# A change to a kernel

A Trainium2 kernel in raw Bass. Each change is traced through the code before it is run; then its result is given, and at the end why.

## The inputs

From the reference program:

~~~python
D_MODEL = 1024
BATCH = 1
SEQ = 1024
DEPTH = 1
EPS = 1e-6
POOL_WINDOWS = (2, 4, 8, 16)
POOL_GROUP = D_MODEL // 8
POOL_WIDTH = len(POOL_WINDOWS) * POOL_GROUP
DIL_PAIRS = ((128, 1), (512, 4), (2048, 16))
DIL_HEADS_PER_GROUP = 4
DIL_HEADS = len(DIL_PAIRS) * DIL_HEADS_PER_GROUP
DIL_HEAD_DIM = 64
DIL_QKV_WIDTH = DIL_HEADS * DIL_HEAD_DIM
DIL_OUT_WIDTH = DIL_HEADS_PER_GROUP * DIL_HEAD_DIM
REL_BUCKETS = 32
REL_MAX_DIST = 2048
SB_HEADS = 4
SB_HEAD_DIM = 128
SB_WIDTH = SB_HEADS * SB_HEAD_DIM
SB_BLOCK = 128
S5_WIDTH = D_MODEL // 2
S5_CH = 16
S5_GROUPS = S5_WIDTH // S5_CH
S5_STATE = 64
FFN_HIDDEN = ((8 * D_MODEL + 3 * 256 - 1) // (3 * 256)) * 256
N_BRANCHES = 4
IN_WIDTH = POOL_WIDTH + 3 * DIL_QKV_WIDTH + 3 * SB_WIDTH + S5_WIDTH
BRANCH_WIDTHS = (POOL_WIDTH, DIL_OUT_WIDTH, SB_WIDTH, S5_WIDTH)
BRANCH_WIDTH = sum(BRANCH_WIDTHS)
DN_HEAD_DIM = 128
DN_WIDTH = D_MODEL // 2
DN_HEADS = DN_WIDTH // DN_HEAD_DIM
SHORT_CONV = 4
GLA_VAL_DIM = 128
def setup_inputs(seed=0):
    out = dict(first_inputs(seed))
    for name, value in second_inputs(seed + 1).items():
        if name != "x":
            out[name + "_2"] = value
    return out
def setup_inputs(seed=0):
    import zlib
    import numpy as np
    out = dict(_drawn_inputs(seed))
    spreads = {}
    factors = {'pool_scale': 3.018,
     's5_a_re': 200.0,
     's5_a_im': 62.72,
     's5_log_dt': 64.0,
     's5_b_re': 64.0,
     's5_b_im': 64.0,
     's5_c_re': 64.0,
     's5_c_im': 64.0,
     'ffn_norm_g': 2.955}
    for name, (base, spread) in spreads.items():
        noise = np.random.default_rng([zlib.crc32(name.encode()), seed]).standard_normal(out[name].shape)
        drawn = base * np.exp(spread * noise) if base else spread * noise
        out[name] = jnp.asarray(drawn.astype(out[name].dtype))
    for name, factor in factors.items():
        out[name] = (out[name] * factor).astype(out[name].dtype)
    return out
~~~

## The kernel

This version passes the check below. Parts that the changes do not touch are left out, as marked.

~~~python
import math
import numpy as np
import concourse.bass as bass
from concourse import mybir
from concourse.alu_op_type import AluOpType as ALU
F32 = mybir.dt.float32
F32R = mybir.dt.float32r
I32 = mybir.dt.int32
ACT = mybir.ActivationFunctionType
AXX = mybir.AxisListType.X
T = 1024
NEG = -1.0e30
# ... lines 13 to 33 left out
def shape_constants():
# ... lines 35 to 55 left out
    for g, d in enumerate(DILS):
# ... lines 57 to 59 left out
            pen[:, g, dist + 127] = 0.0
    c["hot"] = np.concatenate([hot.reshape(32, 1152), np.zeros((96, 1152), np.float32)])
    c["pen"] = pen.reshape(128, 1152)[0:4]
    blk = np.where(i[:, None] // 64 == i[None, :] // 64, 0.0, NEG).astype(np.float32)
# ... lines 64 to 69 stand in the diff
        for ft in fts:
# ... lines 71 to 77 stand in the diff
            if ft:
                plan.append((f"w_br{b}", ft - 1, 0, kt))
    tiles("w_in", range(34, 38), 8)
    tiles("w_gate", [24], 8)
    tiles("w_glu", [x for i in range(4) for x in (i, i + 4)], 4)
    merge(3, 4)
    tiles("w_in", range(0, 4), 8)
    merge(0, 4)
# ... lines 86 to 94 stand in the diff
    for n in FFN_CUT:
        tiles("w_up", [x for i in range(k0, k0 + n) for x in (i, i + 22)], 8)
        tiles("w_down", range(8), n, k0)
        k0 += n
    tiles("w_in2", [28], 8)
    for hp in range(2):
        for h in (2 * hp, 2 * hp + 1):
            tiles("w_in2", [h, 4 + h, 8 + h, 12 + h], 8)
    for hp in range(2):
        tiles("w_in2", [16 + hp, 18 + hp], 8)
        tiles("w_in2", [20 + 2 * hp, 21 + 2 * hp, 24 + 2 * hp, 25 + 2 * hp], 8)
    tiles("w_o", range(8), 8)
# ... lines 107 to 114 left out
TB = 4 * T
# ... lines 116 to 154 left out
class Signals:
# ... lines 156 to 168 left out
    def give(self, kind, *which):
        return self.count(kind, which, 1)
    def land(self, kind, *which):
        return self.count(kind, which, 16)
# ... lines 173 to 175 left out
    def then_inc(self, *a):
        return self
    def activation(self, *a, **k):
        return self
# ... lines 180 to 183 left out
    def dma_start(self, *a, **k):
        return self
# ... lines 186 to 209 left out
class Engine:
    def __init__(self, e, signals, own):
        self.e, self.signals, self.own, self.n, self.past, self.products = e, signals, own, 0, {}, 0
    def wait_ge(self, kind, *which):
        if (kind, which) == (self.own, (0,)):
            return
        name, value = self.signals.at(kind, which)
        if value > self.past.get(name, 0):
            self.e.wait_ge(self.signals.sems[name], value)
            self.past[name] = value
# ... lines 220 to 225 left out
    def next_product(self, name, ft, k0=0):
# ... lines 227 to 241 left out
    def of(self, name):
        return self.aps[self.place[name]]
def build(nc, A, out, scr, spill, bsc):
    from contextlib import ExitStack
    ctx = ExitStack()
    with ctx:
        sig = Signals(lambda kind: ctx.enter_context(nc.semaphore(kind)))
        give, land = sig.give, sig.land
        named = [0]
        def mem(name, addr, shape, dt=F32):
            named[0] += 1
            h = nc.alloc_sbuf_tensor_at(f"{name}_{named[0]}", list(shape), dt, offset=addr)
            return h[tuple(slice(None) for _ in shape)]
        def tile(name, addr, dt=F32):
            return mem(name, addr, [128, T], dt)
# ... lines 257 to 259 left out
        psum = Pairs(pairs)
# ... lines 261 to 274 left out
        XH = [mem("xhi", base0, [128, 8, T], F32R), mem("xlo", base0 + 8 * TB, [128, 8, T], F32R)]
        heap = base0 + 16 * TB
        y_at = heap + 8 * TB
        work_at = heap + 16 * TB
        Y = [mem("yhi", y_at, [128, 4, T], F32R), mem("ylo", y_at + 4 * TB, [128, 4, T], F32R)]
        merged = mem("merged", heap, [128, 8, T])
# ... lines 281 to 285 left out
        def load_weights(sp, i):
# ... lines 287 to 289 left out
            sp.e.dma_start(raws[i % RING][:, 0:kt, :], A[name][ft, :, k0:k0 + kt, :]).then_inc(*land(f"w_raw{i % RING}", i))
        def weights_hi(act, i):
            kt = PLAN[i][3]
            act.wait_ge(f"w_raw{i % RING}", i)
            if i >= RING:
                act.wait_ge("prod", i - RING)
# ... lines 296 to 301 left out
        def begin_sp(sp, name, ft, k0=0):
            i = sp.next_product(name, ft, k0)
            if 1 <= i and i + 5 < len(PLAN):
                load_weights(sp, i + 5)
            return i
        def begin_act(act, name, ft, k0=0):
            i = act.next_product(name, ft, k0)
            if 1 <= i and i + 2 < len(PLAN):
                weights_hi(act, i + 2)
            return i
        def begin_dve(dve, name, ft, k0=0):
            i = dve.next_product(name, ft, k0)
            if 1 <= i and i + 2 < len(PLAN):
                weights_lo(dve, i + 2)
            return i
        dense = [0, 1, 2]
        def product_steps(pe, ring, name, ft, xs, *until, k0=0, order=None):
            i = pe.next_product(name, ft, k0)
            s, kt = i % RING, PLAN[i][3]
            assert kt == len(xs)
            ps = psum.take(pe, ring, i, *until)
            pe.wait_ge("w_lo", i)
            ins = None
            for at, k in enumerate(order or range(kt)):
                hi, lo, ready = xs[k]
                pe.wait_ge(*ready)
                for n, (w, x) in enumerate(((whis, hi), (whis, lo), (wlos, hi))):
                    for h in range(2):
                        ins = pe.e.matmul(ps[:, h * 512:(h + 1) * 512], w[s][:, k, :], x[:, h * 512:(h + 1) * 512],
                                          start=(at == 0 and n == 0), stop=(at == kt - 1 and n == 2))
                if at == kt - 1:
                    ins.then_inc(*give("prod", i))
                yield
        def product(*args, **kw):
            for _ in product_steps(*args, **kw):
                pass
# ... lines 338 to 357 left out
        def drive(gens):
            gens = list(gens)
            while gens:
                for g in list(gens):
                    try:
                        next(g)
                    except StopIteration:
                        gens.remove(g)
# ... lines 366 to 369 left out
        def input_sp(sp):
            sp.e.dma_start(V, A["vecs"]).then_inc(*land("c_vecs"))
            sp.e.dma_start(ident, A["c_ident"]).then_inc(*land("c_ident"))
            sp.e.dma_start(BC.rearrange("p a b c -> p a (b c)"), A["s5bc"]).then_inc(*land("c_s5bc"))
            sp.e.dma_start(cpos, A["c_tpos"][:, 0:128]).then_inc(*land("c_pos"))
            for k in range(8):
                sp.e.dma_start(X[:, k, :], A["xT"][:, k, :]).then_inc(*land(f"lane{k}", "x"))
# ... lines 377 to 416 left out
        XN = [(XH[0][:, k, :], XH[1][:, k, :], ("xn_lo", k)) for k in range(8)]
# ... lines 418 to 560 left out
        def s5_sp(sp):
            begin_sp(sp, "w_in", 34)
            begin_sp(sp, "w_in", 35)
            sp.e.dma_start(hot, A["c_hot"]).then_inc(*land("c_hot"))
            sp.e.dma_start(pen, A["c_pen"]).then_inc(*land("c_pen"))
            sp.e.dma_start(relb, A["rel_bias"]).then_inc(*land("c_relb"))
            sp.wait_ge("bias_row", 2)
            sp.e.dma_start(bsc, brow).then_inc(*land("bsc"))
            sp.wait_ge("s5_ks", 1, 1)
            sp.wait_ge("s5_mzero")
            for q in range(8):
                sp.e.dma_start(Mk[16 * q:16 * q + 16, :, 16 * q:128], Ks[:, :, 0:128 - 16 * q]).then_inc(*land("s5_mk", q))
# ... lines 573 to 582 left out
        def s5_pe(pe):
            ring = [0, 1]
# ... lines 585 to 655 left out
        def s5_act(act):
            def u_tile(f):
                i = begin_act(act, "w_in", 34 + f)
                act.wait_ge("prod", i)
# ... lines 660 to 668 left out
            for hf in range(2):
# ... lines 670 to 681 left out
                else:
                    i = begin_act(act, "w_gate", 24)
                    act.wait_ge("prod", i)
                    act.e.activation(g_early, psum.of(i), ACT.Sigmoid).then_inc(*give("gate", 3, 0))
# ... lines 686 to 701 left out
            for f in range(4):
                begin_act(act, "w_glu", f)
                i = begin_act(act, "w_glu", f + 4)
                act.wait_ge("prod", i)
                if f >= 2:
                    act.wait_ge("glu", f - 2)
                act.e.activation(sgl[f % 2], psum.of(i), ACT.Sigmoid).then_inc(*give("glu_sig", f))
            for f in range(4):
                act.wait_ge("glu", f)
                hi_of(act, Y[0][:, f, :], U[:, f, :], "ys5_hi", f)
        def s5_dve(dve):
# ... lines 713 to 812 left out
            for f in range(4):
                i = begin_dve(dve, "w_glu", f)
                dve.wait_ge("prod", i)
# ... lines 816 to 820 left out
                dve.e.tensor_tensor(U[:, f, :], U[:, f, :], sgl[f % 2], ALU.mult).then_inc(*give("glu", f))
# ... lines 822 to 826 left out
        COND = {0: cond_tiles(work_at), 2: cond_tiles(work_at), 4: cond_tiles(work_at + 2 * TB)}
        def cond_sp(sp, j0):
            adr, _ = COND[j0]
            def load(i):
                j, k = j0 + i // 8, i % 8
                if i >= 3:
                    sp.wait_ge("ada", j0, i - 3)
                sp.e.dma_start(adr[i % 3], A["w_ada"][k, :, j * T:(j + 1) * T]).then_inc(*land(f"adr{i % 3}", j0, i))
            load(0)
            load(1)
            for i in range(16):
                yield
                if i + 2 < 16:
                    load(i + 2)
                if i % 8 == 7:
                    yield
                    yield
# ... lines 844 to 866 left out
        def cond_pe(pe, j0):
            _, ada = COND[j0]
# ... lines 869 to 879 left out
        SG = {3: [sgl[0], sgl[1]], 0: None, 1: None, 2: None}
        BEFORE = {0: 3, 1: 0, 2: 1}
        KT = {3: 4, 0: 4, 1: 2, 2: 4}
        def gate_buffer(b, ft):
            if b == 3:
                return g_early if ft == 0 else SG[3][(ft - 1) % 2]
# ... lines 886 to 892 stand in the diff
                if ft < 7:
                    gate(ft + 1)
                if ft == 0 and branch:
                    branch(pe)
                next(beside, None)
                product(pe, dense, f"w_br{b}", ft, ys, ("merged", 3, ft) if b == 3 else ("br", b, ft))
                next(beside, None)
                next(beside, None)
            for _ in beside:
# ... lines 902 to 907 stand in the diff
                    act.wait_ge("merged", b, ft - 2)
                else:
                    act.wait_ge(*clear)
                act.e.activation(gate_buffer(b, ft), psum.of(i), ACT.Sigmoid).then_inc(*give("gate", b, ft))
            if b != 3:
                gate(0)
            for ft in range(8):
                if ft < 7:
                    gate(ft + 1)
                if ft == 0 and branch:
                    branch(act)
                begin_act(act, f"w_br{b}", ft)
                if done:
# ... lines 921 to 927 stand in the diff
                if ft < 7:
                    gate(ft + 1)
                if ft == 0 and branch:
                    branch(dve)
                next(beside, None)
# ... lines 933 to 939 stand in the diff
                    dve.e.tensor_tensor(g, psum.of(i), g, ALU.mult).then_inc(*give("br", b, ft))
                    dve.wait_ge("br", b, ft)
                    dve.wait_ge("merged", BEFORE[b], ft)
                    dve.e.tensor_tensor(merged[:, ft, :], merged[:, ft, :], g, ALU.add).then_inc(*give("merged", b, ft))
                next(beside, None)
                next(beside, None)
                if done:
# ... lines 947 to 958 stand in the diff
                begin_sp(sp, f"w_br{b}", ft)
                next(beside, None)
# ... lines 961 to 966 stand in the diff
        psets = [[mem("pool", work_at + 2304 + (3 * a + b) * 4160, [128, PADW + T]) for b in range(3)] for a in range(2)]
        pool_top = work_at + 2304 + 6 * 4160
        SG[0] = [tile("sg", pool_top + n * TB) for n in range(2)]
        YPOOL = [(Y[0][:, f, :], Y[1][:, f, :], ("yp_lo", f)) for f in range(4)]
        def window_tiles(g):
            u, s, s2 = psets[g % 2]
            src, dst = u, s
            for _ in range(g + 1):
                src, dst = dst, (s2 if dst is s else s)
            return u, s, s2, src, dst
        def pool_sp(sp):
            sp.wait_ge("merged", 3, 7)
            sp.wait_ge("mod", 1)
            sp.e.dma_start(cnt, A["c_cnt"]).then_inc(*land("c_cnt"))
            sp.e.dma_start(pw, A["pool_w"]).then_inc(*land("c_pw"))
# ... lines 982 to 997 left out
        def pool_act(act):
            act.wait_ge("merged", 3, 7)
            act.wait_ge("mod", 1)
            for g in range(4):
                i = begin_act(act, "w_in", g)
                act.wait_ge("prod", i)
# ... lines 1004 to 1014 left out
        def pool_dve(dve):
            dve.wait_ge("merged", 3, 7)
# ... lines 1017 to 1020 left out
            for g in range(4):
                w = 2 << g
                begin_dve(dve, "w_in", g)
                u, s, s2, _, _ = window_tiles(g)
# ... lines 1025 to 1029 left out
                while step < w:
                    if step > 1:
                        dve.wait_ge(*dve.last)
                    dve.e.tensor_tensor(dst[:, PADW:], src[:, PADW:], src[:, PADW - step:PADW + T - step], ALU.add).then_inc(*dve.step())
# ... lines 1034 to 1047 left out
        def pool_rest_sp(sp):
            sp.wait_ge("yp_lo", 3)
        blkm = mem("blk", y_at, [128, 128])
        dbias = mem("dbias", y_at + 512, [128, 4, 256])
# ... lines 1052 to 1057 stand in the diff
        dstat = [mem("dstat", y_at + 66048 + 64 * n, [128, 8]) for n in range(3)]
        dO = [mem("dO", y_at + 66240 + 1088 * n, [128, 264]) for n in range(4)]
        def dil_width(g, blk):
            full = (g == 0 and blk > 0) or (g == 1 and blk % 2 == 1)
# ... lines 1062 to 1073 left out
        def dil_sp(sp):
            sp.wait_ge("merged", 0, 7)
            sp.wait_ge("mod", 3)
            sp.e.dma_start(blkm, A["c_blk"]).then_inc(*land("c_blk"))
            def queries(g):
                for ft in (4 + 2 * g, 5 + 2 * g):
                    begin_sp(sp, "w_in", ft)
                    for _ in range(8):
                        yield
            for g in range(3):
# ... lines 1084 to 1086 left out
                for n, h in enumerate(HN_):
                    src = bass.AP(tensor=bsc.tensor, offset=bsc.offset + (h * 3 + g) * 384, ap=[[1, 128], [1, 256]])
                    sp.e.dma_start(dbias[:, n, :], src).then_inc(*land(f"dbias{n}", g))
                if g == 0:
# ... lines 1091 to 1097 stand in the diff
                        next(side, None)
                    if i >= 3:
                        u = 8 * g + i - 3
                        sp.wait_ge("dil_oc", u)
                        sp.wait_ge("dil_e", u, 3)
                        for x, (to, of) in enumerate(dil_stores(g, i - 3)):
                            sp.e.dma_start(to, of).then_inc(*land(f"dil_st{u % 4}{x}", u))
                for _ in side:
                    pass
        def dil_pe(pe):
            side_ring, s_ring, t_ring, o_ring = [0], [3], [1], [2]
            def queries(ring, g):
                for n, ft in enumerate((4 + 2 * g, 5 + 2 * g)):
                    yield from product_steps(pe, ring, "w_in", ft, XN, ("dil_q", g, n))
# ... lines 1112 to 1134 left out
            def outs(g, blk):
# ... lines 1136 to 1141 left out
                for n, h in enumerate(HN_):
# ... lines 1143 to 1145 left out
                ins.then_inc(*give("dil_o", u))
            for g in range(3):
                if g == 0:
                    drive([queries(dense, 0)])
                for n in range(2):
                    product(pe, dense, "w_in", 10 + 2 * g + n, XN, ("dil_k", g, n))
                for n in range(2):
                    product(pe, dense, "w_in", 16 + 2 * g + n, XN, ("dil_v", g, n))
# ... lines 1154 to 1160 stand in the diff
                        next(side, None)
                    if i < 8:
                        scores(g, i)
# ... lines 1164 to 1167 left out
                for _ in side:
                    pass
        def dil_act(act):
            def queries(g):
                for n, ft in enumerate((4 + 2 * g, 5 + 2 * g)):
                    i = begin_act(act, "w_in", ft)
                    for _ in range(7):
                        yield
                    act.wait_ge("prod", i)
                    if g == 2:
                        act.wait_ge("dil_o", 7)
                    act.e.copy(Qs[g % 2][:, n, :].rearrange("p (r l) -> p l r", r=DILS[g]),
                               psum.of(i).rearrange("p (l r) -> p l r", r=DILS[g])).then_inc(*give("dil_q", g, n))
                    yield
# ... lines 1182 to 1191 left out
            def values(g, blk):
# ... lines 1193 to 1196 left out
                if u >= 2:
                    act.wait_ge("dil_o", u - 2)
                act.e.copy(dP[u % 2][:, :, 0:nk, :], tv[:, :, 0:nk, :]).then_inc(*give("dil_p", u))
            act.wait_ge("merged", 0, 7)
            act.wait_ge("mod", 3)
            for g in range(3):
                if g == 0:
                    drive([queries(0)])
                for n in range(4):
                    i = begin_act(act, "w_in", (10, 11, 16, 17)[n] + 2 * g)
                    act.wait_ge("prod", i)
                    if g:
# ... lines 1209 to 1215 stand in the diff
                        next(side, None)
                    if i < 8:
                        scores(g, i)
                    if 0 <= i - 2 < 8:
# ... lines 1220 to 1225 stand in the diff
                    begin_dve(dve, "w_in", ft)
                    for _ in range(8):
                        yield
# ... lines 1229 to 1253 left out
            def outs(g, blk):
                u = 8 * g + blk
                dve.wait_ge("dil_o", u)
                dve.e.tensor_copy(dO[u % 4][:, 0:256], psum.of(f"dilo{u}")[:, 0:256]).then_inc(*give("dil_oc", u))
            dve.wait_ge("ada_mm", 3)
            for g in range(3):
                if g == 0:
                    drive([queries(0)])
                for ft in (10 + 2 * g, 11 + 2 * g):
                    begin_dve(dve, "w_in", ft)
                for n in range(2):
                    begin_dve(dve, "w_in", 16 + 2 * g + n)
                    dve.wait_ge("dil_vT", g, n)
# ... lines 1267 to 1273 stand in the diff
                        next(side, None)
                    if i < 8:
                        scores(g, i)
                    if 0 <= i - 3 < 8:
                        outs(g, i - 3)
                for _ in side:
                    pass
        dR = mem("dR", work_at + 2 * TB, [128, 3, 8, 264])
        dM = mem("dM", work_at + 2 * TB + 25344, [128, 8, 4])
        dE = mem("dE", work_at + 2 * TB + 25472, [128, 3, 8, 4])
        dD = mem("dD", work_at + 2 * TB + 25856, [128, 8, 4])
        dD2 = mem("dD2", work_at + 2 * TB + 25984, [128, 8, 4])
        dyc = tile("dyc", work_at + 2 * TB + 26112)
        SG[1] = [tile("sg", work_at + n * TB) for n in range(2)]
        sb_first = [tile("sbfirst", y_at + n * TB) for n in (3, 7, 2)]
        YDIL = [(Y[0][:, f, :], Y[1][:, f, :], ("yd_lo", f)) for f in range(2)]
        def combine_sp(sp):
            for u in range(20, 24):
                dil_stored(sp, u)
            sp.wait_ge("dil_o", 23)
            for g in range(3):
                sp.e.dma_start(dR[:, g, :, :], scr[g].rearrange("(a p) c -> p a c", p=128)).then_inc(*land(f"dR{g}"))
# ... lines 1296 to 1307 left out
        def combine_act(act):
# ... lines 1309 to 1311 left out
            for n, ft in enumerate((22, 26, 30)):
                i = begin_act(act, "w_in", ft)
                act.wait_ge("prod", i)
# ... lines 1315 to 1318 left out
        def combine_dve(dve):
# ... lines 1320 to 1347 left out
            for ft in (22, 26, 30):
                begin_dve(dve, "w_in", ft)
            for f in range(2):
                dve.wait_ge("yd_t", f)
                if f:
                    dve.wait_ge("yd_lo", 0)
# ... lines 1354 to 1364 stand in the diff
        sbwk = [(mem("sbt1", x, [128, 512]), mem("sbt2", y, [128, 512]), mem("sbhi", x, [128, 512], F32R), mem("sblo", y, [128, 512], F32R))
                for x, y in wk_at]
        sbacc = mem("sbacc", work_at + 38912, [128, 512])
        YSB = [(Y[0][:, h, :], Y[1][:, h, :], ("ysb_lo", h, 1)) for h in range(4)]
# ... lines 1369 to 1379 left out
        def sb_sp(sp):
            sp.wait_ge("merged", 1, 7)
            sp.wait_ge("mod", 5)
            sp.e.dma_start(negU, A["c_negU"]).then_inc(*land("c_negU"))
# ... lines 1384 to 1389 stand in the diff
                kb, cs = u["kb"], u["cs"]
                qT, kT = sb_qk[u["h"] % 2]
                z = bank.take(pe, zring, f"sbz{u['n']}", ("sb_w" if u["first"] else "sb_z", u["n"]))
# ... lines 1393 to 1398 left out
            def weights(u):
                cs, n = u["cs"], u["n"]
                _, _, hi, lo = sbwk[n % 5]
# ... lines 1402 to 1407 left out
                if u["kb"] > 0:
                    c = bank.take(pe, col, f"sbc{n}", ("sb_acc", n, 1))
                    pe.e.matmul(c[:, cs], rO, hi[:, cs], start=True, stop=False)
                    pe.e.matmul(c[:, cs], rO, lo[:, cs], start=False, stop=True).then_inc(*give("sb_e", n, 1))
# ... lines 1412 to 1419 left out
            def qkv(h):
                yield from product_steps(pe, ring, "w_in", 22 + h, XN, ("sb_q", h))
                yield from product_steps(pe, ring, "w_in", 26 + h, XN, ("sb_k", h))
                yield from product_steps(pe, ring, "w_in", 30 + h, XN, ("sb_v", h))
            for p in range(2, 8):
                bank.read_by[p] = [x for x in psum.read_by.get(p // 2, ())]
            for h in range(4):
# ... lines 1427 to 1433 stand in the diff
                    if i > 0:
                        next(side, None)
                        next(side, None)
# ... lines 1437 to 1442 left out
                for _ in side:
# ... lines 1444 to 1446 left out
        def sb_act(act):
# ... lines 1448 to 1458 left out
            def parts(u):
                cs, n = u["cs"], u["n"]
                _, t2, hi, _ = sbwk[n % 5]
# ... lines 1462 to 1478 left out
            def qkv(h):
                for name, ft, fn in (("sb_q", 22, None), ("sb_k", 26, None), ("sb_v", 30, None)):
                    i = begin_act(act, "w_in", ft + h)
                    for _ in range(7):
                        yield
                    if name == "sb_q":
                        act.wait_ge("prod", i)
                        if h >= 2:
                            act.wait_ge("sb_o", 12 * (h - 1) - 1)
                        act.e.mul(sb_qk[h % 2][0], psum.of(i), 128.0 ** -0.5).then_inc(*give("sb_q", h))
                    if name == "sb_v":
                        act.wait_ge("prod", i)
                        act.wait_ge("sb_vt", h - 1)
                        act.e.copy(sbv, psum.of(i)).then_inc(*give("sb_v", h))
                    yield
            act.wait_ge("merged", 1, 7)
            act.wait_ge("mod", 5)
            act.wait_ge("c_negU")
            act.e.copy(rU, negU).then_inc(*give("sb_ones", 0))
            act.wait_ge("sb_mo")
# ... lines 1499 to 1505 stand in the diff
                    if i > 0:
                        next(side, None)
                        next(side, None)
# ... lines 1509 to 1534 left out
        def sb_dve(dve):
# ... lines 1536 to 1540 left out
            def parts(u):
                cs, n = u["cs"], u["n"]
                _, t2, hi, lo = sbwk[n % 5]
# ... lines 1544 to 1563 left out
            def values(u):
                if u["kb"] == 0:
# ... lines 1566 to 1568 left out
                    lo_of(dve, Y[1][:, h, qs], bank.of(f"sbo{h}{qc}"), Y[0][:, h, qs], "ysb_lo", h, qc)
            def qkv(h):
                for name, ft in (("sb_q", 22), ("sb_k", 26), ("sb_v", 30)):
                    i = begin_dve(dve, "w_in", ft + h)
                    for _ in range(7):
                        yield
                    if name == "sb_k":
                        dve.wait_ge("prod", i)
                        if h >= 2:
# ... lines 1578 to 1590 stand in the diff
                    if i > 0:
                        next(side, None)
                        next(side, None)
                    if i < n:
# ... lines 1595 to 1597 left out
                    if 0 <= i - 2 < n:
                        weights(units[i - 2])
                    if 0 <= i - 3 < n:
                        values(units[i - 3])
                for _ in side:
                    pass
        SG[2] = [tile("sg", work_at + n * TB) for n in range(2)]
# ... lines 1605 to 1615 stand in the diff
        X2 = merged
        xls = [tile("xl", base0 + (8 * n + 7) * TB) for n in range(2)]
        sq_acc = tile("sqacc", work_at)
        sq_tmp = tile("sqtmp", work_at + TB)
        HN = [(XH[0][:, k, :], XH[1][:, k, :], ("hn_lo", k)) for k in range(8)]
        def out_sp(sp):
            for ft in range(8):
                sp.wait_ge("prod", OUT0 - 1)
                if ft >= 2:
                    sp.wait_ge("x2", ft - 2)
                sp.e.dma_start(xls[ft % 2], A["xT"][:, ft, :]).then_inc(*land(f"lane{ft % 2}", "x", ft))
# ... lines 1627 to 1630 left out
        def out_act(act):
            for k in range(4, 8):
                act.wait_ge("merged", 2, k)
                act.wait_ge("prod", OUT0 - 1)
# ... lines 1635 to 1642 left out
        def out_dve(dve):
# ... lines 1644 to 1650 left out
            for ft in range(8):
                i = begin_dve(dve, "w_out", ft)
                dve.wait_ge("prod", i)
# ... lines 1654 to 1670 left out
        FH, FSG, _, FUV = ffn_tiles(y_at + TB, False)
# ... lines 1672 to 1696 left out
        def ffn1_act(act):
            for c, k0, n in PARTS:
                for i in range(k0, k0 + n):
# ... lines 1700 to 1709 left out
                    if c:
                        act.wait_ge("prod", DOWN_END[c - 1])
# ... lines 1712 to 1725 left out
        def ffn1_dve(dve, before_root):
            for c, k0, n in PARTS:
                for i in range(k0, k0 + n):
# ... lines 1729 to 1735 left out
                    dve.wait_ge("prod", j)
# ... lines 1737 to 1740 left out
                    dve.wait_ge("prod", j)
# ... lines 1742 to 1747 left out
                for ft in range(8):
                    j = begin_dve(dve, "w_down", ft, k0)
                    dve.wait_ge("prod", j)
# ... lines 1751 to 1777 left out
        def ffn2_act(act):
            for c, k0, n in PARTS:
                for i in range(k0, k0 + n):
                    for v in range(2):
                        j = begin_act(act, "w_up2", 22 * v + i)
                        act.wait_ge("prod", j)
# ... lines 1784 to 1789 left out
                    if c:
                        act.wait_ge("prod", DOWN2_END[c - 1])
# ... lines 1792 to 1794 left out
        def ffn2_dve(dve):
            for v in range(2):
                dve.e.memset(GSG[v][:, 0:FPAD], 0.0).then_inc(*give("f2_zero", v))
            for c, k0, n in PARTS:
                for i in range(k0, k0 + n):
                    u = GUV[i % 2]
                    for v in range(2):
# ... lines 1802 to 1809 left out
                        dve.e.scalar_tensor_tensor(dst, raw[:, 1:T + 1], w[1], dst, ALU.mult, ALU.add).then_inc(*dve.step())
                        dve.wait_ge(*dve.last)
                        dve.e.scalar_tensor_tensor(dst, raw[:, 0:T], w[0], dst, ALU.mult, ALU.add).then_inc(*give("f2_conv", v, i))
# ... lines 1813 to 1819 left out
                for ft in range(8):
                    j = begin_dve(dve, "w_down2", ft, k0)
                    dve.wait_ge("prod", j)
# ... lines 1823 to 1834 left out
        COMB = [[comb[:, 32 * n + 8 * j:32 * n + 8 * j + 8] for j in range(4)] for n in range(2)]
# ... lines 1836 to 1889 left out
        def mean_dve(dve, ln, mu):
            dve.wait_ge(f"{ln}_s")
            dve.e.tensor_scalar(mu, psum.of(f"{ln}_s"), 1.0 / T, None, ALU.mult).then_inc(*give(f"{ln}_mu"))
# ... lines 1893 to 1964 left out
        def proj_sp(sp):
            begin_sp(sp, "w_in2", 28)
            sp.wait_ge("ln0_lo", 7)
            for name, dst in (("upper", upper), ("mS", mS), ("mT", mT), ("lev", lev), ("mG", mG)):
                sp.e.dma_start(dst, A["c_" + name]).then_inc(*land("c_" + name))
            sp.e.dma_start(g2, A["gate2"]).then_inc(*land("c_g2"))
            puts = iter(range(8))
            def project(ft):
                begin_sp(sp, "w_in2", ft)
                for _ in range(4):
                    k = next(puts, None)
                    if k is not None:
                        sp.wait_ge("put", k)
                        sp.e.dma_start(spill[:, k, :], X2[:, k, :]).then_inc(*land(f"lane{k}", "spill"))
            def away(ft):
                project(ft)
                sp.wait_ge("z_out", ft)
                sp.e.dma_start(spill[:, 8 + SLOT[ft], :], work_tile("z", ft)).then_inc(*land(f"away{SLOT[ft]}", 0))
# ... lines 1983 to 1994 left out
        def proj_pe(pe):
# ... lines 1996 to 2002 left out
            def gates():
# ... lines 2004 to 2042 left out
        def proj_act(act):
            later = []
            puts = iter(range(8))
            def put():
                _, _, ga, ba = COMB[0]
# ... lines 2048 to 2058 left out
            def gates():
                act.wait_ge("abt", 1)
                act.e.activation(beta, abt[:, :, 4:8], ACT.Sigmoid).then_inc(*give("beta"))
# ... lines 2062 to 2078 left out
            def conv(ft):
                i = begin_act(act, "w_in2", ft)
                work_free(act, "raw", ft)
                act.wait_ge("prod", i)
# ... lines 2083 to 2095 left out
            def away(ft):
                i = begin_act(act, "w_in2", ft)
                work_free(act, "z", ft)
                act.wait_ge("prod", i)
# ... lines 2100 to 2105 left out
            act.wait_ge("prod", i)
# ... lines 2107 to 2115 left out
            for hp in range(2):
                for ft in (16 + hp, 18 + hp):
# ... lines 2118 to 2121 left out
                    act.wait_ge("prod", i)
                    for k in range(8):
                        act.wait_ge(f"lane{k}", "spill")
                    act.e.mul(gq0 if ft == 16 else gk0, psum.of(i), 0.125 if ft == 16 else 1.0).then_inc(*give("gqk", ft))
                    projected()
                for ft in (20 + 2 * hp, 21 + 2 * hp):
                    i = begin_act(act, "w_in2", ft)
                    work_free(act, "v", ft)
                    act.wait_ge("prod", i)
# ... lines 2131 to 2134 left out
        def proj_dve(dve):
# ... lines 2136 to 2141 left out
            def gates():
# ... lines 2143 to 2181 left out
            def token(ft):
                dve.wait_ge("tok", ft)
                if ft < 16:
                    if ft == 8:
                        for k in range(8):
                            dve.wait_ge(f"lane{k}", "spill")
# ... lines 2188 to 2301 left out
        def prep_dve(dve, b, wb, before):
            Mm, Tm, Yy, Ml = wb
            Zb, ATb = Z[:, b, :], AT[:, b, :]
            if before is None:
                dve.wait_ge("prod", O0 - 1)
# ... lines 2307 to 2367 left out
        def delta_pe(pe):
            for p in range(4):
                bank.read_by[2 * p] = bank.read_by[2 * p + 1] = psum.read_by.get(p, ())
            ring = list(range(8))
            for r in range(2):
                drive([prep_pe(pe, ring, b, WB[n]) for n, b in enumerate(ROUNDS[r])])
            ring, o_ring = [0, 1, 2, 3], [4, 5, 6, 7]
# ... lines 2375 to 2524 left out
        def gla_sp(sp):
            sp.wait_ge("rc_o", 7, 3)
            sp.e.dma_start(scanm, A["c_scanm"]).then_inc(*land("c_scanm"))
            for h in range(4):
                sp.wait_ge(f"away{h}", 0)
                sp.e.dma_start(zD[h], spill[:, 8 + h, :]).then_inc(*land(f"away{h}", "back"))
            for x, (dst, s) in enumerate(((GQ[1], 8), (GK[1], 9))):
                sp.wait_ge(f"away{s}", 0)
                sp.e.dma_start(dst, spill[:, 8 + s, :]).then_inc(*land(f"away{s}", "back"))
            for hp in range(2):
                for hh in range(2):
# ... lines 2536 to 2538 left out
                    sp.e.dma_start(NORM[f][1], spill[:, 8 + f, :]).then_inc(*land(f"away{f}", "back"))
# ... lines 2540 to 2667 left out
        def o_sp(sp):
# ... lines 2669 to 2671 left out
            for k in range(8):
                sp.e.dma_start(X1[:, k, :], spill[:, k, :]).then_inc(*land(f"lane{k}", "back"))
# ... lines 2674 to 2685 left out
        def o_dve(dve):
# ... lines 2687 to 2689 left out
            for ft in range(8):
                i = begin_dve(dve, "w_o", ft)
                dve.wait_ge("prod", i)
# ... lines 2693 to 2702 left out
        def ln1_act(act):
# ... lines 2704 to 2708 left out
            _, _, ga, ba = COMB[1]
# ... lines 2710 to 2737 left out
        def ln2_sp(sp):
            for k in range(8):
                sp.wait_ge("xo", k)
                sp.e.dma_start(out[:, k, :], X1[:, k, :]).then_inc(*land(f"lane{k}", "out"))
            for k in range(8):
                sp.wait_ge(f"lane{k}", "out")
        def tensor(pe):
# ... lines 2745 to 2758 left out
            drive([gla_pe(pe, 0), gla_pe(pe, 1), norms(pe, norm_pe)])
# ... lines 2760 to 2763 left out
        def scalar(act):
            input_act(act)
            s5_act(act)
            merge_act(act, 3, ("glu", 3))
            pool_act(act)
            merge_act(act, 0, ("merged", 3, 7), branch=lambda e: pool_mix_act(e, 3))
# ... lines 2770 to 2776 stand in the diff
            proj_act(act)
            delta_act(act)
            act.e.preload_act_table_set("natural_log_exp_and_others")
            drive([gla_act(act, 0), gla_act(act, 1), norms(act, norm_act)])
# ... lines 2781 to 2784 left out
        def vector(dve):
            input_dve(dve)
            s5_dve(dve)
            merge_dve(dve, 3, beside=cond_dve(dve, 0))
            pool_dve(dve)
            merge_dve(dve, 0, branch=lambda e: pool_mix_dve(e, 3), beside=cond_dve(dve, 2))
# ... lines 2791 to 2797 stand in the diff
            ln0_dve(dve)
            proj_dve(dve)
            delta_dve(dve)
            drive([gla_dve(dve, 0), gla_dve(dve, 1), norms(dve, norm_dve)])
# ... lines 2802 to 2805 left out
        def gpsimd(pool):
            s5_pool(pool)
            sb_pool(pool)
# ... lines 2809 to 2821 stand in the diff
            gla_sp(sp)
            o_sp(sp)
            ffn2_sp(sp)
# ... lines 2825 to 2829 left out
        psum.read_by, psum.place = {}, {}
        bank.read_by, bank.place = {}, {}
        dense[:] = [0, 1, 2]
# ... lines 2833 to 2885 left out
def kernel(**inputs):
    import concourse.bacc as bacc
    from concourse.bass_utils import run_bass_kernel_spmd
    arrays = layouts(inputs)
    nc = bacc.Bacc("TRN2", target_bir_lowering=False, num_devices=1)
# ... lines 2891 to 2897 stand in the diff
    o = r.results[0]["out_0"]
    return np.ascontiguousarray(o.transpose(1, 0, 2).reshape(1024, T).T).reshape(1, T, 1024)
~~~

## The check

Each version is built for the chip and then run in the instruction-level simulator with its race detector on. The run must end, and the outputs must be finite and agree with the reference within bounds. A version can fail by a data race, a semaphore race, a deadlock, NaN or inf, wrong values, a read of memory that it has not written, or a refusal by the build. The simulator fills memory that was never written with NaN and refuses most reads of bytes that still belong to an earlier tile. The race detector takes semaphore waits and drains, with what follows from them, as order. Queue order serves between TensorE's matmuls and transposes, except in the row-tile case below; on another engine it does not order a compute instruction's write after an earlier compute instruction's read, whatever the distance. It also counts as data races, when nothing orders them, two engines on one PSUM bank and 32-partition quadrant, reads included; two matmuls from different row tiles of one tiling mode into one bank and quadrant; and two Pool instructions in which different Q7 cores both read or both write the same 16 partitions, the cores being counted from each operand's start partition. A wait on an engine's compute instruction covers its earlier compute instructions. Most reads of SBUF or PSUM bytes last written under another tensor's name are refused, padding included.

## Change 1, to the kernel above

~~~diff
--- before.py
+++ after.py
@@ -64,6 +64,10 @@
     c["blk"] = blk
     return {k: np.ascontiguousarray(v) for k, v in c.items()}
 CONST_SHAPES = {k: v.shape for k, v in shape_constants().items()}
+EARLY_DIL = ((1, 2), (1, 4))
+EARLY_SB = ((2, 2), (2, 4), (2, 0))
+RESIDENT = ((2, 0),)
+EARLY = EARLY_DIL + EARLY_SB
 def weight_plan():
     plan = []
     def tiles(name, fts, kt, k0=0):
@@ -71,7 +75,7 @@
             plan.append((name, ft, k0, kt))
     def merge(b, kt, beside=()):
         for ft in range(9):
-            if ft < 8 and (b, ft) != (3, 0):
+            if ft < 8 and (b, ft) != (3, 0) and (b, ft) not in EARLY:
                 plan.append(("w_gate", b * 8 + ft, 0, 8))
             if ft == 1:
                 plan.extend(("w_in", x, 0, 8) for x in beside)
@@ -86,9 +90,11 @@
     tiles("w_in", [4, 5], 8)
     for g in range(3):
         tiles("w_in", [10 + 2 * g, 11 + 2 * g, 16 + 2 * g, 17 + 2 * g] + ([6 + 2 * g, 7 + 2 * g] if g < 2 else []), 8)
+    tiles("w_gate", [8 * b + ft for b, ft in EARLY_DIL], 8)
     merge(1, 2, (22, 26, 30))
     for h in range(1, 4):
         tiles("w_in", [22 + h, 26 + h, 30 + h], 8)
+    tiles("w_gate", [8 * b + ft for b, ft in EARLY_SB], 8)
     merge(2, 4)
     tiles("w_out", range(8), 8)
     k0 = 0
@@ -886,7 +892,8 @@
             return SG[b][ft % 2]
         def merge_pe(pe, b, ys, branch=None, beside=iter(())):
             def gate(ft):
-                product(pe, dense, "w_gate", b * 8 + ft, XN, ("gate", b, ft))
+                if (b, ft) not in EARLY:
+                    product(pe, dense, "w_gate", b * 8 + ft, XN, ("gate", b, ft))
             if b != 3:
                 gate(0)
             for ft in range(8):
@@ -902,6 +909,8 @@
                 pass
         def merge_act(act, b, clear, branch=None, done=None):
             def gate(ft):
+                if (b, ft) in EARLY:
+                    return
                 i = begin_act(act, "w_gate", b * 8 + ft)
                 act.wait_ge("prod", i)
                 if ft - 2 >= (1 if b == 3 else 0):
@@ -921,7 +930,8 @@
                     done(act, ft)
         def merge_dve(dve, b, branch=None, beside=iter(()), done=None):
             def gate(ft):
-                begin_dve(dve, "w_gate", b * 8 + ft)
+                if (b, ft) not in EARLY:
+                    begin_dve(dve, "w_gate", b * 8 + ft)
             if b != 3:
                 gate(0)
             for ft in range(8):
@@ -933,7 +943,7 @@
                 i = begin_dve(dve, f"w_br{b}", ft)
                 g = gate_buffer(b, ft)
                 dve.wait_ge("prod", i)
-                dve.wait_ge("gate", b, ft)
+                dve.wait_ge("gate_in" if (b, ft) in EARLY and (b, ft) not in RESIDENT else "gate", b, ft)
                 if b == 3:
                     dve.e.tensor_tensor(merged[:, ft, :], psum.of(i), g, ALU.mult).then_inc(*give("merged", b, ft))
                 else:
@@ -947,12 +957,22 @@
                     done(dve, ft)
             for _ in beside:
                 pass
-        def merge_sp(sp, b, branch=None, beside=iter(())):
+        def merge_sp(sp, b, clear, branch=None, beside=iter(())):
+            def gate(ft):
+                if (b, ft) not in EARLY:
+                    begin_sp(sp, "w_gate", b * 8 + ft)
+                elif (b, ft) not in RESIDENT:
+                    if ft - 2 >= (1 if b == 3 else 0):
+                        sp.wait_ge("merged", b, ft - 2)
+                    else:
+                        sp.wait_ge(*clear)
+                    sp.wait_ge("gate_out", b, ft)
+                    sp.e.dma_start(gate_buffer(b, ft), spill[:, 18 + 8 * b + ft, :]).then_inc(*land("gate_in", b, ft))
             if b != 3:
-                begin_sp(sp, "w_gate", b * 8)
+                gate(0)
             for ft in range(8):
                 if ft < 7:
-                    begin_sp(sp, "w_gate", b * 8 + ft + 1)
+                    gate(ft + 1)
                 if ft == 0 and branch:
                     branch(sp)
                 next(beside, None)
@@ -961,6 +981,31 @@
                 next(beside, None)
             for _ in beside:
                 pass
+        def early_pe(pe, ring, gates):
+            for b, ft in gates:
+                yield from product_steps(pe, ring, "w_gate", 8 * b + ft, XN, ("gate", b, ft))
+        def early_act(act, gates, into, clear):
+            for n, (b, ft) in enumerate(gates):
+                i = begin_act(act, "w_gate", 8 * b + ft)
+                for _ in range(7):
+                    yield
+                act.wait_ge("prod", i)
+                act.wait_ge("gate_out", *gates[n - 1]) if n else act.wait_ge(*clear)
+                act.e.activation(into, psum.of(i), ACT.Sigmoid).then_inc(*give("gate", b, ft))
+                yield
+        def early_dve(dve, gates):
+            for b, ft in gates:
+                begin_dve(dve, "w_gate", 8 * b + ft)
+                for _ in range(8):
+                    yield
+        def early_sp(sp, gates, into):
+            for b, ft in gates:
+                begin_sp(sp, "w_gate", 8 * b + ft)
+                for _ in range(8):
+                    yield
+                if (b, ft) not in RESIDENT:
+                    sp.wait_ge("gate", b, ft)
+                    sp.e.dma_start(spill[:, 18 + 8 * b + ft, :], into).then_inc(*land("gate_out", b, ft))
         PADW = 16
         cnt = mem("cnt", work_at, [128, 64])
         pw = mem("pw", work_at + 256, [128, 4, 128])
@@ -1052,6 +1097,7 @@
         Qs = [mem("Qs", y_at + 4608 + n * 8192, [128, 2, T]) for n in range(2)]
         K2 = mem("K2", y_at + 20992, [128, 2, T])
         Vf = mem("Vf", y_at + 29184, [128, 2, T])
+        dil_gate = tile("dgate", y_at + 29184)
         Vt = mem("Vt", y_at + 37376, [128, 8, 256])
         dS = [mem("dS", y_at + 45568 + n * TB, [128, 4, 256]) for n in range(3)]
         dP = [mem("dP", y_at + 57856 + n * TB, [128, 4, 2, 128]) for n in range(2)]
@@ -1091,7 +1137,7 @@
                     drive([queries(0)])
                 for ft in (10 + 2 * g, 11 + 2 * g, 16 + 2 * g, 17 + 2 * g):
                     begin_sp(sp, "w_in", ft)
-                side = queries(g + 1) if g < 2 else iter(())
+                side = queries(g + 1) if g < 2 else early_sp(sp, EARLY_DIL, dil_gate)
                 for i in range(11):
                     if i > 1:
                         next(side, None)
@@ -1154,7 +1200,7 @@
                     ps = psum.take(pe, dense, f"dilv{g}{n}", ("dil_vt", g, n))
                     pe.wait_ge("dil_v", g, n)
                     transposed(pe, ps, Vf[:, n, :], 8, "dil_vT", g, n)
-                side = queries(side_ring, g + 1) if g < 2 else iter(())
+                side = queries(side_ring, g + 1) if g < 2 else early_pe(pe, side_ring, EARLY_DIL)
                 for i in range(11):
                     if i > 1:
                         next(side, None)
@@ -1209,7 +1255,7 @@
                         act.wait_ge("dil_o", 8 * g - 1)
                     o = (K2 if n < 2 else Vf)[:, n % 2, :].rearrange("p (r l) -> p l r", r=DILS[g])
                     act.e.copy(o, psum.of(i).rearrange("p (l r) -> p l r", r=DILS[g])).then_inc(*give("dil_k" if n < 2 else "dil_v", g, n % 2))
-                side = queries(g + 1) if g < 2 else iter(())
+                side = queries(g + 1) if g < 2 else early_act(act, EARLY_DIL, dil_gate, ("dil_vT", 2, 1))
                 for i in range(11):
                     if i > 1:
                         next(side, None)
@@ -1220,6 +1266,7 @@
                         values(g, i - 2)
                 for _ in side:
                     pass
+            act.wait_ge("gate_out", *EARLY_DIL[-1])
         def dil_dve(dve):
             def queries(g):
                 for ft in (4 + 2 * g, 5 + 2 * g):
@@ -1267,7 +1314,7 @@
                     if g:
                         dve.wait_ge("dil_o", 8 * g - 1)
                     dve.e.tensor_copy(Vt[:, :, 128 * n:128 * n + 128], psum.of(f"dilv{g}{n}").rearrange("p (b f) -> p b f", b=8)).then_inc(*give("dil_vt", g, n))
-                side = queries(g + 1) if g < 2 else iter(())
+                side = queries(g + 1) if g < 2 else early_dve(dve, EARLY_DIL)
                 for i in range(11):
                     if i > 1:
                         next(side, None)
@@ -1354,11 +1401,11 @@
                 dve.e.tensor_copy(dyc, psum.of(f"yd{f}")).then_inc(*give("yd_c", f))
                 dve.wait_ge("yd_hi", f)
                 lo_of(dve, Y[1][:, f, :], dyc, Y[0][:, f, :], "yd_lo", f)
-        negU = mem("negU", work_at, [128, 128])
-        negO = mem("negO", work_at + 512, [128, 128])
-        rU = mem("rU", work_at + 1024, [128, 128], F32R)
-        rO = mem("rO", work_at + 1536, [128, 128], F32R)
-        sbv = tile("sbv", work_at + 2048)
+        sbv = tile("sbv", work_at)
+        negU = mem("negU", work_at + TB, [128, 128])
+        negO = mem("negO", work_at + TB + 512, [128, 128])
+        rU = mem("rU", work_at + TB + 1024, [128, 128], F32R)
+        rO = mem("rO", work_at + TB + 1536, [128, 128], F32R)
         sb_qk = [sb_first[0:2], [tile("sbqk", work_at + 6144 + n * TB) for n in range(2)]]
         sbVt = mem("sbVt", work_at + 14336, [128, 8, 128])
         wk_at = [(work_at + 18432 + 4096 * n, work_at + 18432 + 4096 * n + 2048) for n in range(5)]
@@ -1384,6 +1431,7 @@
             for h in range(1, 4):
                 for ft in (22 + h, 26 + h, 30 + h):
                     begin_sp(sp, "w_in", ft)
+            drive([early_sp(sp, EARLY_SB, sbv)])
         def sb_pe(pe):
             ring, zring, col, oring = [0], [2, 3, 4], [5], [6, 7]
             def scores(u):
@@ -1427,7 +1475,7 @@
                 ps = psum.take(pe, ring, f"sbvt{h}", ("sb_vt", h))
                 pe.wait_ge("sb_v", h) if h else pe.wait_ge("sb_q0", 2)
                 transposed(pe, ps, sbv if h else sb_first[2], 8, "sb_vT", h)
-                side = qkv(h + 1) if h < 3 else iter(())
+                side = qkv(h + 1) if h < 3 else early_pe(pe, ring, EARLY_SB)
                 units = SBU[h]
                 n = len(units)
                 for i in range(n + 3):
@@ -1499,7 +1547,7 @@
             act.e.copy(rO, negO).then_inc(*give("sb_ones", 1))
             act.e.preload_act_table_set("natural_log_exp_and_others")
             for h in range(4):
-                side = qkv(h + 1) if h < 3 else iter(())
+                side = qkv(h + 1) if h < 3 else early_act(act, EARLY_SB, sbv, ("sb_vT", 3))
                 units = SBU[h]
                 n = len(units)
                 for i in range(n + 3):
@@ -1578,13 +1626,14 @@
                             dve.wait_ge("sb_o", 12 * (h - 1) - 1)
                         dve.e.tensor_copy(sb_qk[h % 2][1], psum.of(i)).then_inc(*give("sb_k", h))
                     yield
+            dve.wait_ge("merged", 1, 7)
             dve.e.memset(negO, -1.0).then_inc(*give("sb_mo"))
             for h in range(4):
                 dve.wait_ge("sb_vT", h)
                 if h:
                     dve.wait_ge("sb_o", 12 * h - 1)
                 dve.e.tensor_copy(sbVt.rearrange("p a b -> p (a b)"), psum.of(f"sbvt{h}")).then_inc(*give("sb_vt", h))
-                side = qkv(h + 1) if h < 3 else iter(())
+                side = qkv(h + 1) if h < 3 else early_dve(dve, EARLY_SB)
                 units = SBU[h]
                 n = len(units)
                 for i in range(n + 3):
@@ -1605,11 +1654,11 @@
         WX = [mem("wxhi", work_at + 2 * TB, [128, 4, T], F32R), mem("wxlo", work_at + 6 * TB, [128, 4, T], F32R)]
         OUT0 = PLAN.index(("w_out", 0, 0, 8))
         MX = [((WX, Y)[k // 4][0][:, k % 4, :], (WX, Y)[k // 4][1][:, k % 4, :], ("mx_lo", k)) for k in range(8)]
-        def early_act(act, ft):
+        def merged_hi(act, ft):
             if ft < 4:
                 act.wait_ge("merged", 2, ft)
                 hi_of(act, MX[ft][0], merged[:, ft, :], "mx_hi", ft)
-        def early_dve(dve, ft):
+        def merged_lo(dve, ft):
             if ft < 4:
                 dve.wait_ge("mx_hi", ft)
                 lo_of(dve, MX[ft][1], merged[:, ft, :], MX[ft][0], "mx_lo", ft)
@@ -2770,7 +2819,7 @@
             dil_act(act)
             merge_act(act, 1, ("dil_o", 23), branch=combine_act)
             sb_act(act)
-            merge_act(act, 2, ("ysb_lo", 3, 1), done=early_act)
+            merge_act(act, 2, ("ysb_lo", 3, 1), done=merged_hi)
             out_act(act)
             ffn1_act(act)
             ln0_act(act)
@@ -2791,7 +2840,7 @@
             dil_dve(dve)
             merge_dve(dve, 1, branch=combine_dve, beside=cond_dve(dve, 4))
             sb_dve(dve)
-            merge_dve(dve, 2, done=early_dve)
+            merge_dve(dve, 2, done=merged_lo)
             last_square = out_dve(dve)
             ffn1_dve(dve, last_square)
             comb_dve(dve)
@@ -2809,13 +2858,13 @@
         def sync(sp):
             input_sp(sp)
             s5_sp(sp)
-            merge_sp(sp, 3, beside=cond_sp(sp, 0))
+            merge_sp(sp, 3, ("glu", 3), beside=cond_sp(sp, 0))
             pool_sp(sp)
-            merge_sp(sp, 0, branch=pool_rest_sp, beside=cond_sp(sp, 2))
+            merge_sp(sp, 0, ("merged", 3, 7), branch=pool_rest_sp, beside=cond_sp(sp, 2))
             dil_sp(sp)
-            merge_sp(sp, 1, branch=combine_sp, beside=cond_sp(sp, 4))
+            merge_sp(sp, 1, ("dil_o", 23), branch=combine_sp, beside=cond_sp(sp, 4))
             sb_sp(sp)
-            merge_sp(sp, 2)
+            merge_sp(sp, 2, ("ysb_lo", 3, 1))
             out_sp(sp)
             ffn1_sp(sp)
             proj_sp(sp)
@@ -2891,7 +2940,7 @@
     A = {k: nc.dram_tensor("in_" + k, v.shape, F32, kind="ExternalInput").ap() for k, v in arrays.items()}
     out = nc.dram_tensor("out_0", (128, 8, T), F32, kind="ExternalOutput").ap()
     scr = nc.dram_tensor("scr", (3, T, 264), F32, kind="Internal").ap()
-    spill = nc.dram_tensor("spill", (128, 18, T), F32, kind="Internal").ap()
+    spill = nc.dram_tensor("spill", (128, 50, T), F32, kind="Internal").ap()
     bsc = nc.dram_tensor("bsc", (4, 3, 384), F32, kind="Internal").ap()
     build(nc, A, out, scr, spill, bsc)
     r = run_bass_kernel_spmd(nc, [{"in_" + k: v for k, v in arrays.items()}], core_ids=[0])
~~~

### Trace

1. Hunks in order.
- Constants: `EARLY_DIL` (1,2),(1,4); `EARLY_SB` (2,2),(2,4),(2,0); `RESIDENT` (2,0).
- `weight_plan`: these gates leave `merge` and stand before `merge(1, ...)` and `merge(2, 4)`.
- `merge_pe/act/dve`: `gate` skips early gates; DVE waits `gate_in` for the four spilled ones.
- `merge_sp`: new `clear`; DMA from `spill[:, 18+8b+ft]` into `gate_buffer`, signal `gate_in`.
- New `early_pe/act/dve/sp`; signals `gate`, `gate_out`.
- `dil_gate` at `y_at + 29184`, over `Vf`.
- `dil_sp/pe/act/dve`: side work for g = 2; closing wait in `dil_act`.
- `sbv` moves to `work_at`; `negU`, `negO`, `rU`, `rO` move behind it.
- `sb_sp/pe/act/dve`: side work for h = 3; new `merged` wait before the memset.
- Renames to `merged_hi/lo`; `clear` arguments; `spill` grows from 18 to 50 rows.

2. Plan order. Dilated part: ..., w_in 14, 15, 20, 21, then w_gate 10, 12, then w_gate 8, 9, w_in 22, 26, 30, w_br1 0, w_gate 11 is preceded by w_br1 1. By `merge`: ft=0 gate 8; ft=1 gate 9, beside, br 0; ft=2 br 1; ft=3 gate 11, br 2. Engine loop: gate(0); ft=0 gate(1), branch, br 0; ft=1 gate(2) skipped, br 1; ft=2 gate(3), br 2. These agree, so gate 11 follows br 1 and precedes br 2. For b=2: early w_gate 18, 20, 16, then gate 17, br 0. `gate(0)` is skipped on all four engines. Order matches.

3. Spill rows. 18+8+2 = 28, 30, 36, 38, all below 50 and above the old rows 0..17. Each is written by `early_sp` (`gate_out`) and read after `sp.wait_ge("gate_out", b, ft)`. DMA runs SBUF to DRAM and back in fp32 from SP; the sigmoid reads PSUM on ScalarE. All operands are legal.

4. `dil_gate` against `Vf`. `Vf` spans 29184..37376, `dil_gate` 29184..33280, that is `Vf[:, 0]`. Its readers are the transposes signalling `dil_vT`; the first sigmoid waits `("dil_vT", 2, 1)`, which covers n=0. The second waits `gate_out (1,2)`, so the store has read the tile. `Vf` is not read after g=2 in the printed lines. With `y_at = heap + 8 TB`, `work_at = y_at + 32768`, so `dil_gate` runs 512 bytes into `SG[1][0]`. Hence the closing `act.wait_ge("gate_out", 1, 4)` before `merge_act` writes gate (1,0) there. The lower part lies in `Y[1][:, 3]` (28672..32768), which is `sb_first[1]` (n=7), written in `combine_act`; the copy lines are left out, but the function runs on ScalarE after that wait. Closed.

5. Do semaphores mix? `land("gate_out", b, ft)` uses one kind for five... four stores: (1,2), (1,4), (2,2), (2,4), values 16, 32, 48, 64 if one semaphore serves a kind. The Trainium skill, "DMA: Bandwidth & Descriptors", warns that two DMAs in flight on one semaphore can meet a wait early. Store n+1 waits `gate`, whose sigmoid waited on store n at its full count, so only one is in flight. For `gate_in`: load (1,4) waits `merged (1,2)`, which DVE gives after waiting `gate_in (1,2)`. Load (2,2) waits `merged (2,0)`, after all of merge 1; load (2,4) waits `merged (2,2)`. Serial as well. The `gate` kind is given by ScalarE only, in program order. The body of `count` is left out.

6. Reload into `SG[b][0]`. Load (1,2) at ft=1 waits `merged (1,0)`, the last read of that buffer. Load (1,4) waits `merged (1,2)`. ScalarE's gate (1,6) waits `merged (1,4)`, which follows the landing of (1,4). DVE writes `g` in place after `gate_in`. The `clear` branch in `merge_sp` is never taken, since ft-2 is 0 or 2. b=2 is the same chain.

7. PSUM ring [0] in the side work. `early_pe` takes the pair with release `("gate", b, ft)`. Gate (1,4) takes pair 0 after sigmoid (1,2). Later takes in the dense ring wait on `gate (1,4)`. For h=3 ring [0] holds `sbvt3`, released by `sb_vt 3`, then three gate products in turn.

8. Deadlock in the dilated loop? `early_sp` yields 8 times, then waits `gate (1,2)` on its ninth step. The loop steps from i=2; at one step per trip that is i=10, at two i=6 (a left-out line decides). ScalarE issues the sigmoid on its eighth step, the same position as the query copy in passing code; it needs `prod` and `dil_vT`, neither behind SP's later stores. The second sigmoid is ScalarE's sixteenth step and waits the store from SP's ninth step. Before that step SP waits `dil_oc` and `dil_e` of u = 16+i-3 from earlier trips, which ScalarE and PE issue before their sixteenth step. Weight loads run five products ahead, so w_gate 10 and 12 were loaded during w_in 14..21. No cycle.

9. Deadlock in `sb_sp`? SP begins w_gate 18, waits `gate (2,2)`, stores, begins 20, waits, stores, begins 16. Weights for 18, 20, 16 were issued at the begins of w_in 25, 29, 33 or earlier. ScalarE's begin of w_gate 16 (index i) runs `weights_hi(i+2)`, loaded at SP's begin of i-3, before any blocking wait. In `merge_sp`, of the weight loads the wait on `merged (b,0)` precedes only those five products ahead; br 0 is already loaded. No cycle.

10. New layout of the stick-breaking tiles. `sbv` 0..4096, `negU` 4096..4608, `negO` ..5120, `rU` ..5632, `rO` ..6144, where `sb_qk[1]` begins. Total unchanged. The small tiles now lie in `SG[1][1]` (4096..8192), last read by `merged (1,7)`. SP and ScalarE wait `merged (1,7)`. The memset of `negO` previously lay in `SG[1][0]`; now its neighbour on DVE is the add reading `g` for ft=7, and the new `dve.wait_ge("merged", 1, 7)` orders it. `sbv` over `SG[1][0]` is written by ScalarE after the same wait. `SG[2][1]` over `rU`, `rO` is first written by gate (2,1) after `clear = ("ysb_lo", 3, 1)`, as ft-2 < 0. The first early sigmoid into `sbv` waits `sb_vT 3`, the last transpose of it.

11. Who writes gate (2,0)? `early_act` runs `act.e.activation(into, psum.of(i), ACT.Sigmoid)` with `into = sbv`, after `gate_out (2,4)`; `early_sp` skips the store for it. The reader is `merge_dve`: `g = gate_buffer(2, 0)` returns `SG[2][0]`, from `SG[2] = [tile("sg", work_at + n * TB) ...]`. `mem` allocates a new tensor each call, `f"{name}_{named[0]}"`, so `sbv_N` and `sg_M` share bytes work_at..+4096 under two names. Is anything written under `SG[2][0]` before the first read? `merge_act.gate(0)` returns at once because (2,0) is in `EARLY`; `merge_sp.gate(0)` does nothing because it is in `RESIDENT`. Then `dve.e.tensor_tensor(g, psum.of(i), g, ALU.mult)` for b=2, ft=0 reads `g`. The wait `("gate", 2, 0)` orders it and the values are right, but the bytes were last written under `sbv`. The check refuses most reads of bytes last written under another tensor's name. The diff does not alias `SG[2][0]` to `sbv`, and `return SG[b][ft % 2]` is unchanged. This occurs on every schedule.

12. Remaining places. The renames avoid a clash with the new `early_act` and `early_dve`, and both call sites follow. Sigmoids inside the exp/ln loop need another table set; the Trainium skill, "ScalarE: Activation LUTs", states the compiler puts a load before each activation needing one, which costs time only.

13. Weighing. Plan order, spill rows, semaphores, PSUM and waits close on quoted lines, and no race precedes merge 2. The read of `SG[2][0]` at b=2, ft=0 takes bytes owned by `sbv`, certain on every schedule. The forecast is a refused read of another tile's data.

Verdict before the run: it reads memory that it has not written, or goes out of bounds (chance of passing: 6 in 100).

### Result

The version read memory that it had not written, or went out of bounds.

~~~text
RuntimeError: Attempt to read data for sbuf tensor sg_158_206 (id: 163) accessed memory that's potentially conflicting with
  - sbv_129_177 (line 259, 
~~~

## Trying a fix

Step 11 found this fault: `sg_158_206` (id 163) is `SG[2][0]`, read by merge 2's first multiply, and `sbv_129_177` is the name under which the resident gate (2, 0) was written. Line 259 belongs to the `sbv` entry, which is cut there. One shared handle is needed.

~~~diff
--- before.py
+++ after.py
@@ -1651,5 +1651,5 @@
                 for _ in side:
                     pass
-        SG[2] = [tile("sg", work_at + n * TB) for n in range(2)]
+        SG[2] = [sbv, tile("sg", work_at + TB)]
         WX = [mem("wxhi", work_at + 2 * TB, [128, 4, T], F32R), mem("wxlo", work_at + 6 * TB, [128, 4, T], F32R)]
         OUT0 = PLAN.index(("w_out", 0, 0, 8))
~~~

`gate_buffer(2, 0)` now returns `sbv`, so the sigmoid, the reloads of gates (2, 2) and (2, 4), gate (2, 6) and the reads in merge 2 all use one name at `work_at`. Addresses, waits and space stay the same, and `SG[2][1]` keeps its 4096-byte offset. The reloads still wait for `merged`. What remains is a race or a later fault that the refusal hid; the traced chains make that unlikely. Chance of passing: 89 in 100.

The patched version passed the check.

The run confirms that one name on the bytes ends the refusal and that no further fault shows in the simulator; the patched version was not run on a chip. It only quiets the check: address, data and order stay as they were, and nothing is given up. The forecast's "the reads in merge 2 all use one name" is false: odd gates use `SG[2][1]`. By the code, returning `sbv` for (2, 0) in `gate_buffer` should also serve; that was not run.

## Why change 1 failed

The deciding rule is the check's: most reads of bytes last written under another tensor's name are refused, and this one is. Before the change, `gate(0)` in `merge_act` wrote `gate_buffer(2, 0)` under the reader's own name; now it returns for gates in `EARLY`. By the code only the checker objects: the bytes are the intended gate and the wait on `("gate", 2, 0)` orders the read (chip not run).

The trace in hindsight. Step 11 decided it, by the right cause.

Step 8 has three false statements. "a left-out line decides": two `next(side, None)` calls per trip are printed, so the ninth step falls at i = 6. "w_gate 10 and 12 were loaded during w_in 14..21": five products ahead, w_gate 10 loads at the begin of w_in 9 and w_gate 12 at w_in 14. "which ScalarE and PE issue": `dil_oc` is given by DVE, in `outs` of `dil_dve`, after it waits for PE's `dil_o`. None of the three changes the finding of no cycle.

Steps 4, 5, 7 and 8 rested on left-out lines: the copies in `combine_act`, the body of `count`, `psum.take`, and the line that gives `dil_e`. Step 13's "close on quoted lines" is therefore false for them. The patched version differs only in `SG[2]`, so its pass settles those doubts and steps 8 and 9 for the simulator.

To carry over. When a change lets one stage leave a result in SBUF for a later stage to read in place, check that writer and reader use the same tensor object, not two allocations at one address, especially where the write under the reader's name is now skipped.
